# A change to a kernel

A Trainium2 kernel in raw Bass for eight cores. Each change is traced through the code before it is run; then its result is given, and at the end why.

## The inputs

From the reference program:

~~~python
D_MODEL = 1024
BATCH = 8
SEQ = 4096
DEPTH = 1
MEM_LEN = 256
HG_HEADS = 4
HG_KEY_DIM = 128
HG_VAL_DIM = 128
HG_KW = HG_HEADS * HG_KEY_DIM
HG_VW = HG_HEADS * HG_VAL_DIM
HG_CHUNK = 64
ATT_Q_HEADS = 8
ATT_KV_HEADS = 2
ATT_GROUP = ATT_Q_HEADS // ATT_KV_HEADS
ATT_HEAD_DIM = 64
ATT_QW = ATT_Q_HEADS * ATT_HEAD_DIM
ATT_KVW = ATT_KV_HEADS * ATT_HEAD_DIM
WINDOW = 128
ATT_BLOCK = 128
ROPE_THETA = 500000.0
ROT_DIM = ATT_HEAD_DIM // 4
MEM_HEADS = 4
MEM_HEAD_DIM = D_MODEL // MEM_HEADS
D_FF = 2816
CONV_WIDTH = 3
NORM_EPS = 1e-6
IN_SPLITS = (HG_KW, HG_KW, HG_KW, HG_VW, HG_VW, ATT_QW, ATT_KVW, ATT_KVW, D_MODEL, D_MODEL)
IN_COLS = sum(IN_SPLITS)
SPLIT_IDX = [int(c) for c in np.cumsum(IN_SPLITS)[:-1]]
def setup_inputs(seed: int = 0) -> dict:
    key = jax.random.key(seed)
    ks = jax.random.split(key, 24)
    def nrm(k, shape, scale):
        return jax.random.normal(k, shape, jnp.float32) * scale
    def gain(k, shape):
        return 1.0 + 0.02 * jax.random.normal(k, shape, jnp.float32)
    L, D = DEPTH, D_MODEL
    return {
        'x': nrm(ks[0], (BATCH, SEQ, D), 1.0),
        'mem': nrm(ks[1], (BATCH, MEM_LEN, D), 1.0),
        'positions': jnp.broadcast_to(jnp.arange(SEQ, dtype=jnp.int32), (BATCH, SEQ)),
        'norm_mix': gain(ks[2], (L, D)),
        'w_in': nrm(ks[3], (L, D, IN_COLS), D ** -0.5),
        'lower_bounds': nrm(ks[4], (2, L + 1, HG_KW), 0.5),
        'hg_norm': gain(ks[5], (L, HG_VW)),
        'attn_sink': nrm(ks[6], (L, ATT_Q_HEADS), 0.5),
        'w_br_rec': nrm(ks[7], (L, HG_VW, D), HG_VW ** -0.5),
        'w_br_att': nrm(ks[8], (L, ATT_QW, D), ATT_QW ** -0.5),
        'w_mix_out': nrm(ks[9], (L, D, D), D ** -0.5),
        'norm_mem': gain(ks[10], (L, D)),
        'norm_mem_kv': gain(ks[11], (L, D)),
        'w_mem_q': nrm(ks[12], (L, D, D), D ** -0.5),
        'w_mem_kv': nrm(ks[13], (L, D, 2 * D), D ** -0.5),
        'w_mem_o': nrm(ks[14], (L, D, D), D ** -0.5),
        'norm_ffn': gain(ks[15], (L, D)),
        'w_up': nrm(ks[16], (L, D, 2 * D_FF), D ** -0.5),
        'conv_w': nrm(ks[17], (L, CONV_WIDTH, D_FF), CONV_WIDTH ** -0.5),
        'conv_b': nrm(ks[18], (L, D_FF), 0.01),
        'w_down': nrm(ks[19], (L, D_FF, D), D_FF ** -0.5),
        'final_norm': gain(ks[20], (D,)),
    }
~~~

## The kernel

This version passes the check below. Parts that the changes do not touch are left out, as marked.

~~~python
import numpy as np
import concourse.bass as bass
import concourse.mybir as mybir
from concourse.bass_utils import run_bass_kernel_spmd
F32 = mybir.dt.float32
BF16 = mybir.dt.bfloat16
I32 = mybir.dt.int32
AF = mybir.ActivationFunctionType
ALU = mybir.AluOpType
D = 1024
KC = 8
T = 512
C = 64
NCH = T // C
# ... lines 15 to 21 left out
PIECE = 2048
NA = 4
NB = 3
# ... lines 25 to 60 left out
def build_wall(inp):
# ... lines 62 to 70 left out
    add(_f_tiles(np.concatenate([ka, _partner(ka, 2)], axis=1)))
# ... lines 72 to 77 left out
    qa = w_in[:, 2560:3072]
    qa_t, qp_t = _f_tiles(pair(qa)), _f_tiles(pair(_partner(qa, 8)))
    add(np.stack([qa_t, qp_t], axis=2))
# ... lines 81 to 90 left out
    add(np.concatenate([wu, wg], axis=2))
# ... lines 92 to 137 left out
class Lane:
    def __init__(self, eng):
        self.e = eng
        self.passed = {}
    def wait_ge(self, sem, n):
        if n > self.passed.get(sem, 0):
# ... lines 144 to 159 stand in the diff
            y = [("sc", NT - 1, p) for p in range(5)]
        else:
            y = [("up", ti - 1, j) for j in range(JF)] + [("dn", ti - 1, j) for j in range(8)]
        if ti >= 2:
            order.append(("finS", ti - 2))
        if ti == NT:
# ... lines 166 to 172 stand in the diff
                  "Y", ("m", ti, 2), ("m", ti, 3), "Y", ("m", ti, 4), ("m", ti, 5), "Y", ("m", ti, 6), ("m", ti, 7), "Y",
                  ("wo", ti, 0), ("wo", ti, 1), ("nmS", ti), "Y", ("nmM", ti), "Y", "Y", ("mq", ti, 0), ("mq", ti, 1), "Y",
                  ("mh", ti, 0), ("mh", ti, 1), "Y", ("mh", ti, 2), "Y", ("mh", ti, 3), ("mh", ti, 4), "Y",
                  ("mo", ti, 0), ("mo", ti, 1), ("nfS", ti), "Y", ("nfM", ti)]
        for st in stages:
            if st == "Y":
                order += [y.pop(0)] if y else []
            elif st[0] != "finM" or ti >= 2:
                order.append(st)
        order += y
    order += [("finS", NT - 1), ("ep", 0), ("finM", NT - 1), ("epS", 0), ("epM", 0)]
    return order
def build_program(SEQ):
    nc = bass.Bass("TRN2", target_bir_lowering=False)
    NT = SEQ // T
# ... lines 188 to 208 left out
    def sb(name, shape, dt):
        return nc.alloc_sbuf_tensor("sb_" + name, shape, dt)
# ... lines 211 to 227 left out
    KmT = sb("KmT", [128, 8, MEM], BF16)
    Vm = sb("Vm", [128, 2, D], BF16)
    WR = sb("WR", [128, (NA + NB) * PIECE], BF16)
    vtok = sb("vtok", [128, 4, 512], BF16)
# ... lines 232 to 237 stand in the diff
    PT = sb("PT", [128, 6, 512], BF16)
    oatok = sb("oatok", [128, 2, 512], BF16)
    dsm = sb("dsm", [128, 2, 8], F32)
    la = sb("la", [128, 4, NCH], F32)
    lbt = sb("lbt", [128, 4, NCH], F32)
    lg = sb("lg", [128, 4, NCH], F32)
    gam = sb("gam", [128, 2, 4, NCH], F32)
# ... lines 245 to 250 left out
    PS = [nc.alloc_psum_tensor(f"ps{i}", [128, 512], F32) for i in range(8)]
    sems = {}
    def S(name):
        if name not in sems:
            sems[name] = nc.alloc_semaphore("s_" + name)
        return sems[name]
# ... lines 257 to 262 left out
    def pr(name, a, b):
        off, _ = pidx[name]
# ... lines 265 to 267 left out
    nbuf = lambda idx: nA if idx % 2 == 0 else nF
# ... lines 269 to 282 left out
    order = stage_order(NT)
    where = {st: i for i, st in enumerate(order)}
    assert len(where) == len(order)
    norm_no = {}
    for st in order:
        if st[0][-1] == "M":
            norm_no[st[0][:-1], st[1]] = len(norm_no)
    nq = lambda kind, t: norm_no[kind, t]
    def squares_home(kind, k):
        if kind in ("n1", "nk"):
            return MGb[:, 4 + k, :] if k < 4 else XF[:, 14 + k, :]
# ... lines 294 to 301 stand in the diff
        return p if u >= 8 else 3 - p
    sc_no, pt_no = {}, {}
    for a in range(NBLK):
        for kv in range(2):
            for s in range(3):
                if 0 <= a - 1 + s < NBLK:
                    sc_no[a, kv, s] = len(sc_no) + 1
                    if s != 1:
                        pt_no[a, kv, s] = len(pt_no) + 1
    blocks_of = lambda a: [s for s in range(3) if 0 <= a - 1 + s < NBLK]
    sc_end = lambda ti: sc_no[4 * ti + 3, 1, 2 if 4 * ti + 4 < NBLK else 1] if ti >= 0 else 0
    bank_of = {}
    loads = {"A": [], "B": []}
    freed = {"A": [], "B": []}
    nslots = {"A": NA, "B": NB}
    def pe_program():
        pe = Lane(nc.tensor)
        PE = nc.tensor
        at = {"pos": 0, "X": 0, "Y": 0}
        bank_free = {}
        def take(ring, key, sem, n):
            b = (4 if ring == "X" else 0) + at[ring] % 4
            at[ring] += 1
            if b in bank_free:
                pe.wait_ge(*bank_free[b])
            bank_free[b] = (sem, n)
            bank_of[key] = b
            return PS[b]
        def weights(ring, name, sem, n, pos=None):
            m = len(loads[ring])
            loads[ring].append(name)
            freed[ring].append((sem, n, at["pos"] if pos is None else pos))
            slot = m % nslots[ring]
            pe.wait_ge(S(f"r{ring}{slot}"), 16 * (m // nslots[ring] + 1))
            o = (slot if ring == "A" else NA + slot) * PIECE
            return WR[:, o:o + PIECE]
        def project(ps, w, o, rhs, N=T, nk=KC, q=None):
            for k in range(nk):
                if q is not None:
                    pe.wait_ge(S("nrm"), 8 * q + k + 1)
                mm = PE.matmul(ps[:, 0:N], w[:, o + k * 128:o + k * 128 + 128], rhs(k), start=(k == 0), stop=(k == nk - 1))
            return mm
        def norm_M(kind, t):
            q = nq(kind, t)
            N = MEM if kind == "nk" else 1 if kind == "ep" else T
            ps = take("Y" if kind in ("fin", "ep") else "X", ("ms", q), S("rs"), 2 * q + 1)
# ... lines 348 to 351 left out
        def fz(u):
            if u < 8:
                pe.wait_ge(S("w_fzb"), 16)
            else:
# ... lines 356 to 362 stand in the diff
                    o, n, q = hd % 2 * 1024, nA, None
                ps = take("X", ("fz", u, hd), S("th"), 4 * u + hd + 1)
                project(ps, w, o, lambda k: n[:, k, :], q=q).then_inc(S("fz"), 1)
        def qr(u):
            pe.wait_ge(S("w_qr"), 16)
# ... lines 368 to 374 stand in the diff
            for blk in range(4):
                ps = take("X", ("ir", u, blk), S("vt"), 4 * u + blk + 1)
                for k in range(KC):
                    mm = PE.matmul(ps[:, :], n[:, k, blk * 128:(blk + 1) * 128], WR[:, 8192 + k * 512:8704 + k * 512],
                                   start=(k == 0), stop=(k == KC - 1))
                mm.then_inc(S("ir"), 1)
        def kv(u):
            pe.wait_ge(S("w_ka"), 16)
            n = nbuf(u)
            for i in range(2):
                ps = take("X", ("r", u, i), S("rt"), 2 * u + i + 1)
                project(ps, WR[:, 12288:14336], i * 1024, lambda k: n[:, k, :]).then_inc(S("qa"), 1)
            pe.wait_ge(S("w_va"), 16)
            ps = take("X", ("va", u), S("vst"), u + 1)
            for blk in range(4):
                for k in range(KC):
                    mm = PE.matmul(ps[:, blk * 128:(blk + 1) * 128], n[:, k, blk * 128:(blk + 1) * 128], VAW[:, k * 128:(k + 1) * 128],
                                   start=(k == 0), stop=(k == KC - 1))
            mm.then_inc(S("va"), 1)
        def mk(i):
            pe.wait_ge(S("mkl"), 16 * (i + 1))
            pe.wait_ge(S("nrm"), 8 * nq("nk", 0) + 8)
# ... lines 397 to 405 left out
            mm.then_inc(S("mk"), 1)
        def kT(u):
# ... lines 408 to 410 left out
            for half in range(2):
                ps = take("X", ("kT", u, half), S("ktok"), 2 * u + half + 1)
                psb = ps[:, :].bitcast(BF16)
                for b in range(2):
                    blk = 2 * half + b
                    for hd in range(4):
                        mm = PE.transpose(psb[:, (b * 4 + hd) * 128:(b * 4 + hd + 1) * 128], kt[:, 4 + hd, blk * 128:(blk + 1) * 128], cb("ident"))
                mm.then_inc(S("kT"), 1)
        def scan_out(u, p):
            pi, qt, v = pair_of(u, p), scan_home(u), vt_home(u)
            o_done = (S("obc"), 4 * u + p + 1) if u < 8 else (S("osum"), 4 * (u - 8) + p + 1)
            pso = take("Y" if u < 8 else "X", ("o", u, p), *o_done)
            pe.wait_ge(S("atm"), 4 * u + p + 1)
            first = 8 * u + 2 * p
            for hd in range(4):
                h = slice(hd * 128, (hd + 1) * 128)
                PE.matmul(pso[:, h], v[:, pi, h], ATm[:, p % 2, h], start=True, stop=False)
                for n in (first, first + 1):
                    if n in (0, 64):
# ... lines 430 to 436 stand in the diff
            if p > 0:
                scan_out(u, p - 1)
            if p == 4:
                return
            ring = "Y" if u < 8 else "X"
            pi, kq, v = pair_of(u, p), scan_home(u), vt_home(u)
            psA = take(ring, ("A", u, p), S("atm"), 4 * u + p + 1)
# ... lines 444 to 450 left out
                pe.wait_ge(S("vt"), 4 * u + 4)
            else:
                pe.wait_ge(S("vld"), 16 * (u - 7))
# ... lines 454 to 460 stand in the diff
                mm.then_inc(S("Up"), 1)
        def q(ti, half):
            for j in (2 * half, 2 * half + 1):
                r = 8 + 4 * ti + j
                w = weights("A", f"q{j}", S("qa"), 2 * r + 2)
                for i in range(2):
                    ps = take("X", ("r", r, i), S("rt"), 2 * r + i + 1)
                    project(ps, w, i * 1024, lambda k: nA[:, k, :]).then_inc(S("qa"), 1)
        def gr(ti):
            for hd in range(4):
                if hd % 2 == 0:
                    w = weights("A", f"gr{hd // 2}", S("gr"), 4 * ti + hd + 2)
                ps = take("X", ("gr", ti, hd), S("sgr"), 4 * ti + hd + 1)
                project(ps, w, hd % 2 * 1024, lambda k: nA[:, k, :]).then_inc(S("gr"), 1)
        def att(ti, k, kvh):
            rows = slice(64 * kvh, 64 * kvh + 64)
            if 1 <= k <= 4:
                a = 4 * ti + k - 1
                po = take("X", ("po", a, kvh), S("od"), 3 * (2 * a + kvh) + 3)
                pe.wait_ge(S("vwld"), 16 * (ti + 1))
                ss = blocks_of(a)
                for s in ss:
                    pe.wait_ge(S("pexp"), sc_no[a, kvh, s])
                    if s != 1:
                        pe.wait_ge(S("pt"), pt_no[a, kvh, s])
# ... lines 486 to 506 left out
        def og1(ti):
# ... lines 508 to 512 left out
        def m(ti, j):
            e = 8 * ti + j
            if j % 2 == 0:
                mg["a"] = weights("A", f"mg{3 * (j // 2)}", S("mga"), e + 1)
            wg = mg["a"] if j % 2 == 0 else mg["b"]
            ps = take("X", ("gr_", e), S("sgg"), 2 * e + 1)
            project(ps, wg, j % 2 * 1024, lambda k: nA[:, k, :]).then_inc(S("mgr"), 1)
            if j % 2:
                mg["c"] = weights("A", f"mg{3 * (j // 2) + 2}", S("ya"), e + 1)
            ps = take("X", ("ga_", e), S("sgg"), 2 * e + 2)
            project(ps, mg["a"] if j % 2 == 0 else mg["c"], 0 if j % 2 else 1024, lambda k: nA[:, k, :]).then_inc(S("mga"), 1)
            if j % 2 == 0:
                mg["b"] = weights("A", f"mg{3 * (j // 2) + 1}", S("mgr"), e + 2, where["m", ti, j + 1])
            wb, o = (mg["c"], 1024) if j % 2 else (mg["b"], 0)
            ps = take("X", ("yr", e), S("mg"), 3 * e + 1)
            pe.wait_ge(S("og"), 4 * ti + 4)
            project(ps, wb, o, lambda k: XA[:, OG + k, :], nk=4).then_inc(S("yr"), 1)
            ps = take("X", ("ya", e), S("mg"), 3 * e + 2)
            pe.wait_ge(S("oac"), 4 * ti + 4)
            project(ps, wb, o + 512, lambda k: XA[:, OA + k, :], nk=4).then_inc(S("ya"), 1)
        def wo(ti, half):
            pe.wait_ge(S("mg"), 24 * ti + 24)
            for j in range(4 * half, 4 * half + 4):
                if j % 2 == 0:
                    w = weights("A", f"wo{j // 2}", S("wo"), 8 * ti + j + 2)
                ps = take("X", ("wo", 8 * ti + j), S("h1"), 8 * ti + j + 1)
                project(ps, w, j % 2 * 1024, lambda k: XA[:, k, :]).then_inc(S("wo"), 1)
        def mq(ti, half):
# ... lines 541 to 545 left out
        def mh(ti, h):
# ... lines 547 to 568 left out
        def mo(ti, half):
# ... lines 570 to 599 left out
        stage = {"n1M": lambda t: norm_M("n1", t), "nkM": lambda t: norm_M("nk", t), "nmM": lambda t: norm_M("nm", t),
# ... lines 601 to 607 left out
    def act_program():
        ac = Lane(nc.scalar)
        act = nc.scalar.activation
        copy = nc.scalar.copy
        eps = sm[:, 48:49]
        def norm_S(kind, t):
            q = nq(kind, t)
            N = MEM if kind == "nk" else 1 if kind == "ep" else T
# ... lines 616 to 636 left out
        def norm_M(kind, t):
            q = nq(kind, t)
            N = MEM if kind == "nk" else 1 if kind == "ep" else T
# ... lines 640 to 645 left out
        def an(idx):
# ... lines 647 to 649 left out
        def fz(u):
            ac.wait_ge(S("kt"), 4 * u)
            if u > 8:
                ac.wait_ge(S("og"), 4 * (u - 8))
                ac.wait_ge(S("msk"), 8 * nq("nf", u - 9) + 8)
            for hd in range(4):
                ac.wait_ge(S("fz"), 4 * u + hd + 1)
                act(TH[:, hd, :], PS[bank_of["fz", u, hd]][:, :], AF.Tanh, scale=0.5).then_inc(S("th"), 1)
        def qr(u):
            for hd in range(4):
                ac.wait_ge(S("qr"), 4 * u + hd + 1)
                ac.wait_ge(S("sqd"), 4 * u + hd - 1)
                act(MG[:, hd % 2, :], PS[bank_of["qr", u, hd]][:, :], AF.Tanh, scale=0.5).then_inc(S("qs"), 1)
        def e1(u):
            d = 1 if u < 8 else 0
            ac.wait_ge(S("smv"), 4)
            ac.wait_ge(S("init"), 1)
            ac.wait_ge(S("kt"), 4 * u)
            ac.wait_ge(S("zz"), u - 8)
            if u >= 10:
                ac.wait_ge(S("msk"), 8 * nq("fin", u - 10) + 8)
            for hd in range(4):
                c = d * 4 + hd
                ac.wait_ge(S("th"), 4 * u + hd + 1)
                act(LF[:, hd, 1:T + 1], TH[:, hd, :], AF.Ln, scale=sm[:, 8 + c:9 + c], bias=sm[:, 16 + c:17 + c]).then_inc(S("lf"), 1)
        def e2(u):
            sign = 1.0 if u < 8 else -1.0
            ac.wait_ge(S("hv"), hv_base(u + 1))
            act(LF[:, :, 1:T + 1], BQ[:, :, :], AF.Exp, scale=sign).then_inc(S("ex"), 1)
# ... lines 679 to 685 stand in the diff
            ac.wait_ge(S("hgo"), 4 * (u - 1))
            v = vt_home(u)
            for blk in range(4):
                ac.wait_ge(S("ir"), 4 * u + blk + 1)
                copy(v[:, blk, :], PS[bank_of["ir", u, blk]][:, :]).then_inc(S("vt"), 1)
        def kv(u):
            ac.wait_ge(S("init"), 1)
            ac.wait_ge(S("vwst"), 16 * u)
            ac.wait_ge(S("va"), u + 1)
            copy(Vw[:, 0:4, :, 0:64], PS[bank_of["va", u]][:, :].rearrange("p (b g c) -> p b g c", b=4, g=2)).then_inc(S("vst"), 1)
        def mk(i):
            ac.wait_ge(S("mk"), i + 1)
            psr = PS[bank_of["mk", i]][:, :].rearrange("p (a b) -> p a b", a=2)
            if i < 4:
                copy(KmT[:, 2 * i:2 * i + 2, :], psr).then_inc(S("mkc"), 1)
            else:
                copy(Vm[:, :, 256 * (i - 4):256 * (i - 3)], psr).then_inc(S("mkc"), 1)
        def kT(u):
            ac.wait_ge(S("Up"), 8 * u)
            ac.wait_ge(S("ogm"), 4 * (u - 8))
            for half in range(2):
                ac.wait_ge(S("kT"), 2 * u + half + 1)
                psb = PS[bank_of["kT", u, half]][:, :].bitcast(BF16)
                copy(ktok[:, 2 * half:2 * half + 2, :], psb.rearrange("p (b n) -> p b n", b=2)).then_inc(S("ktok"), 1)
        def sc(u, p):
# ... lines 711 to 724 stand in the diff
                ac.wait_ge(S(f"obst{g % 3}"), 16 * (g // 3))
                copy(cF[:, g % 3, :], PS[bank_of["o", u, p - 1]][:, :]).then_inc(S("obc"), 1)
            if p > 0 and u >= 8:
                g = 4 * (u - 8) + p - 1
                ac.wait_ge(S("osum"), g + 1)
                ac.wait_ge(S("Up"), 8 * u + 2 * p)
                act(ktok[:, p - 1, :], TH[:, p - 1, :], AF.Square).then_inc(S("ogq"), 1)
        def gr(ti):
            ac.wait_ge(S("ro"), 8 + 4 * ti + 4)
            for hd in range(4):
                ac.wait_ge(S("gr"), 4 * ti + hd + 1)
                act(MG[:, hd, :], PS[bank_of["gr", ti, hd]][:, :], AF.Tanh, scale=0.5).then_inc(S("grt"), 1)
        def att(ti, k, kvh):
            if k <= 3:
                a = 4 * ti + k
                ac.wait_ge(S("pv"), 2 * (a - 1) + kvh + 1)
                for s in blocks_of(a):
                    i = sc_no[a, kvh, s]
                    ac.wait_ge(S("sc"), i)
                    act(PT[:, kvh * 3 + s, :], PS[bank_of["sc", a, kvh, s]][:, :], AF.Exp, scale=0.125).then_inc(S("pexp"), 1)
            if kvh == 1 and k >= 2:
                a = 4 * ti + k - 2
                ac.wait_ge(S("mo"), 8 * ti)
                ac.wait_ge(S("oT"), a + 1)
                psb = PS[bank_of["oT", a]][:, :].bitcast(BF16)
                copy(XA[:, OA:OA + 4, (k - 2) * 128:(k - 1) * 128], psb[:, 0:512].rearrange("p (a b) -> p a b", a=4)).then_inc(S("oac"), 1)
        def og1(ti):
# ... lines 752 to 757 left out
        def m(ti, j):
            e = 8 * ti + j
            ac.wait_ge(S("sgr"), 4 * ti + 4)
            ac.wait_ge(S("mg"), 3 * e - 3)
            for i, name in ((0, "mgr"), (1, "mga")):
                ac.wait_ge(S(name), e + 1)
                act(MG[:, 2 * (j % 2) + i, :], PS[bank_of[("gr_", "ga_")[i], e]][:, :], AF.Tanh, scale=0.5).then_inc(S("sgg"), 1)
        def mq(ti, half):
# ... lines 766 to 769 left out
        def mh(ti, h):
# ... lines 771 to 808 left out
        stage = {"n1M": lambda t: norm_M("n1", t), "nkM": lambda t: norm_M("nk", t), "nmM": lambda t: norm_M("nm", t),
# ... lines 810 to 817 left out
    def dve_program():
        ve = Lane(nc.vector)
        V = nc.vector
        tt, ts, stt = V.tensor_tensor, V.tensor_scalar, V.scalar_tensor_tensor
        tcopy = V.tensor_copy
        def norm_M(kind, t):
            q = nq(kind, t)
            N = MEM if kind == "nk" else 1 if kind == "ep" else T
# ... lines 826 to 851 left out
        def an(idx):
# ... lines 853 to 858 left out
            for s, ph in ((0, "phase_c"), (1, "phase_s")):
                tb = rot[:, s, :]
                ve.wait_ge(S("rp"), b)
                ts(tb, pf, cs("invf"), cs(ph), ALU.mult, ALU.add).then_inc(S("rp"), 1)
                ve.wait_ge(S("rp"), b + 1)
                ts(nint, tb, float(1.0 / (2 * np.pi)), None, ALU.mult).then_inc(S("rp"), 1)
                ve.wait_ge(S("rp"), b + 2)
                tcopy(nf, nint).then_inc(S("rp"), 1)
                ve.wait_ge(S("rp"), b + 3)
                stt(tb, nf, float(-2 * np.pi), tb, ALU.mult, ALU.add).then_inc(S("rp"), 1)
# ... lines 869 to 871 left out
        def rope(r, t1, t2, dst):
            ve.wait_ge(S("ro"), r - 1)
            for i, t in ((0, t1), (1, t2)):
                ve.wait_ge(S("qa"), 2 * r + i + 1)
                tt(t, PS[bank_of["r", r, i]][:, :], rot[:, i, :], ALU.mult).then_inc(S("rt"), 1)
            ve.wait_ge(S("rt"), 2 * r + 2)
            tt(dst, t1, t2, ALU.add).then_inc(S("ro"), 1)
        def kv(u):
            ve.wait_ge(S("sin"), 2 * u + 2)
            ve.wait_ge(S("rp"), 11 * u + 11)
            ve.wait_ge(S("kwst"), 16 * u)
            rope(u, PTf[:, 0, :], PTf[:, 1, :], KTw[:, 0:T])
        def qr(u):
            ve.wait_ge(S(f"sqst{u % 2}"), 16 * (u // 2))
            ve.wait_ge(S("qt"), 4 * (u - 1))
# ... lines 887 to 893 stand in the diff
            for hd in range(4):
                ve.wait_ge(S("lf"), 4 * u + hd + 1)
                if u < 8:
                    V.tensor_tensor_scan(BQ[:, hd, :], LF[:, hd, 0:T], cs("m01"), 0.0, ALU.add, ALU.mult).then_inc(S("cs"), 1)
                else:
                    V.tensor_tensor_scan(BQ[:, hd, :], cs("m01"), LF[:, hd, 1:T + 1], 0.0, ALU.mult, ALU.add).then_inc(S("cs"), 1)
            ve.wait_ge(S("cs"), 4 * u + 4)
            ve.wait_ge(S("lg"), 3 * u)
            bq = chunks(BQ[:, :, :])
            b = hv_base(u)
            if u < 8:
                tcopy(lbt[:], bq[:, :, :, MID]).then_inc(S("hv"), 1)
                tt(la[:], bq[:, :, :, C - 1], bq[:, :, :, MID], ALU.subtract).then_inc(S("hv"), 1)
                ve.wait_ge(S("hv"), b + 2)
                tt(la[:], la[:], chunks(LF[:, :, 1:T + 1])[:, :, :, C - 1], ALU.add).then_inc(S("hv"), 1)
                ref = lbt
            else:
                tcopy(la[:], bq[:, :, :, MID]).then_inc(S("hv"), 1)
                tt(lbt[:], bq[:, :, :, C - 1], bq[:, :, :, MID], ALU.subtract).then_inc(S("hv"), 1)
                ve.wait_ge(S("hv"), b + 2)
                ref = la
            tt(bq, bq, ref[:].unsqueeze(3).to_broadcast([128, 4, NCH, C]), ALU.subtract).then_inc(S("hv"), 1)
            ve.wait_ge(S("hv"), hv_base(u + 1))
            ve.wait_ge(S("gam"), u)
            if u < 8:
                tt(lg[:, :, 0:NCH - 1], la[:, :, 0:NCH - 1], lbt[:, :, 1:NCH], ALU.add).then_inc(S("lg"), 1)
                tt(lg[:, :, NCH - 1:NCH], la[:, :, NCH - 1:NCH], carry[:, 1, :].unsqueeze(2), ALU.add).then_inc(S("lg"), 1)
                ve.wait_ge(S("lg"), 3 * u + 2)
                tcopy(carry[:, 1, :].unsqueeze(2), lbt[:, :, 0:1]).then_inc(S("lg"), 1)
            else:
                tt(lg[:, :, 1:NCH], la[:, :, 1:NCH], lbt[:, :, 0:NCH - 1], ALU.add).then_inc(S("lg"), 1)
                tt(lg[:, :, 0:1], la[:, :, 0:1], carry[:, 0, :].unsqueeze(2), ALU.add).then_inc(S("lg"), 1)
                ve.wait_ge(S("lg"), 3 * u + 2)
                tcopy(carry[:, 0, :].unsqueeze(2), lbt[:, :, NCH - 1:NCH]).then_inc(S("lg"), 1)
        def e3(u):
# ... lines 929 to 933 left out
            for hd in range(4):
                stt(home[:, 4 + hd, :], TH[:, hd, :], -1.0, LF[:, hd, 1:T + 1], ALU.add, ALU.mult).then_inc(S("kt"), 1)
# ... lines 936 to 940 left out
            for hd in range(4):
                c = d * 4 + hd
                stt(home[:, hd, :], home[:, sq_row(u) + hd, :], sm[:, 40 + c:41 + c], BQ[:, hd, :], ALU.mult, ALU.mult).then_inc(S("qt"), 1)
        def sc(u, p):
            if p > 0 and u >= 8:
# ... lines 946 to 949 left out
                tt(TH[:, p - 1, :], PS[bank_of["o", u, p - 1]][:, :], BQ[:, p - 1, :], ALU.add).then_inc(S("osum"), 1)
# ... lines 951 to 956 left out
            tt(ATm[:, p % 2, :].rearrange("p (h t) -> p h t", h=4), PS[bank_of["A", u, p]][:, :].rearrange("p (h t) -> p h t", h=4),
               mask.unsqueeze(1).to_broadcast([128, 4, 128]), ALU.mult).then_inc(S("atm"), 1)
            ve.wait_ge(S("gam"), u + 1)
            for ci in (2 * p, 2 * p + 1):
# ... lines 961 to 976 stand in the diff
            else:
                ve.wait_ge(S("sqd"), 32)
                ve.wait_ge(S("msk"), 8 * nq("n1", NT - 1) + 8)
# ... lines 980 to 982 left out
            for j in (2 * half, 2 * half + 1):
                r = 8 + 4 * ti + j
                rope(r, MG[:, 2 * (r % 2), :], MG[:, 2 * (r % 2) + 1, :], XA[:, QR + j, :])
        def gr(ti):
            ve.wait_ge(S("sc"), sc_end(ti))
            for hd in range(4):
                ve.wait_ge(S("grt"), 4 * ti + hd + 1)
                stt(XA[:, QR + hd, :], MG[:, hd, :], 1.0, PS[bank_of["gr", ti, hd]][:, :], ALU.add, ALU.mult).then_inc(S("sgr"), 1)
        def att(ti, k, kvh):
            if 1 <= k <= 4:
# ... lines 993 to 996 left out
                ve.wait_ge(S("pv"), 2 * a + kvh + 1)
                ve.wait_ge(S("lb"), 2)
                pv = PS[bank_of["po", a, kvh]][:, 0:260].rearrange("p (h c) -> p h c", c=65)
                tt(dsm[:, 0, hs].unsqueeze(2), pv[:, :, 64:65], sm[:, 24 + 4 * kvh:28 + 4 * kvh].unsqueeze(2), ALU.add).then_inc(S("od"), 1)
                ve.wait_ge(S("od"), b + 1)
                V.reciprocal(dsm[:, 1, hs], dsm[:, 0, hs]).then_inc(S("od"), 1)
# ... lines 1003 to 1014 left out
        def og1(ti):
# ... lines 1016 to 1018 left out
        def og2(ti):
# ... lines 1020 to 1025 left out
        def m(ti, j):
            e = 8 * ti + j
            ve.wait_ge(S("hgo"), 4 * (8 + ti) + 4)
            for i, (n, y) in enumerate((("yr", "yr"), ("ya", "ya"))):
                t = MG[:, 2 * (j % 2) + i, :]
                ve.wait_ge(S("sgg"), 2 * e + i + 1)
                ve.wait_ge(S(n), e + 1)
                stt(t, t, 1.0, PS[bank_of[y, e]][:, :], ALU.add, ALU.mult).then_inc(S("mg"), 1)
            ve.wait_ge(S("mg"), 3 * e + 2)
            tt(XA[:, j, :], MG[:, 2 * (j % 2), :], MG[:, 2 * (j % 2) + 1, :], ALU.add).then_inc(S("mg"), 1)
        def wo(ti, half):
            h = hp(ti)
            if ti == 0:
                ve.wait_ge(S("xl1"), 64)
            else:
                ve.wait_ge(S(f"xp{(ti + 1) % 2}"), 16 * ((ti + 1) // 2))
            for j in range(4 * half, 4 * half + 4):
                ve.wait_ge(S("wo"), 8 * ti + j + 1)
                stt(h[:, j, H0:H0 + T], PS[bank_of["wo", 8 * ti + j]][:, :], 0.5, h[:, j, H0:H0 + T], ALU.mult, ALU.add).then_inc(S("h1"), 1)
        def mh(ti, h):
# ... lines 1046 to 1058 left out
        def mo(ti, half):
# ... lines 1060 to 1108 left out
        def ep(_):
            edges(NT)
            ve.wait_ge(S("bnd"), 4 * NT + 4)
            tt(bt[:, 0, :], bnd[:, 0, :], cwh[:, 66:88], ALU.add).then_inc(S("actl"), 1)
            tcopy(bnd[:, 1, :], ucar[:, (NT - 1) % 2, :]).then_inc(S("actl"), 1)
            ve.wait_ge(S("actt"), 1)
            ve.wait_ge(S("actl"), 2)
            stt(bnd[:, 0, :], bt[:, 1, :], 1.0, bt[:, 0, :], ALU.add, ALU.mult).then_inc(S("actl"), 1)
            ve.wait_ge(S("actl"), 3)
            tt(actl[:], bnd[:, 0, :], bnd[:, 1, :], ALU.mult).then_inc(S("actl"), 1)
            h = hp(NT - 1)
            for j in range(8):
                ve.wait_ge(S("dn"), 8 * NT + j + 1)
                w = h[:, j, H0 + T - 1:H0 + T]
                tt(w, w, PS[bank_of["dn", 8 * NT + j]][:, 0:1], ALU.add).then_inc(S("h3"), 1)
        ve.wait_ge(S("par"), 16)
        lbr = pr("lb_raw", 0, 16).rearrange("p (d s h) -> p d s h", d=2, s=2)
        tt(sm[:, 32:40].rearrange("p (d h) -> p d h", d=2), lbr[:, :, 0, :], lbr[:, :, 1, :], ALU.subtract).then_inc(S("smv"), 1)
        ve.wait_ge(S("lb"), 1)
        ts(sm[:, 8:16], sm[:, 0:8], -0.25, 0.25, ALU.mult, ALU.add).then_inc(S("smv"), 1)
        ts(sm[:, 16:24], sm[:, 0:8], 0.25, 0.75, ALU.mult, ALU.add).then_inc(S("smv"), 1)
        ve.wait_ge(S("smv"), 3)
        ts(sm[:, 40:48], sm[:, 8:16], float(-0.5 * 128 ** -0.5), None, ALU.mult).then_inc(S("smv"), 1)
        ts(sm[:, 49:53], pr("hgn", 0, 4), 0.5, None, ALU.mult)
        ts(cwh[:], pr("conv", 0, 88), 0.5, None, ALU.mult).then_inc(S("cwh"), 1)
        ve.wait_ge(S("smv"), 4)
        ve.wait_ge(S("cwh"), 1)
        ve.wait_ge(S("con"), 16)
# ... lines 1137 to 1143 stand in the diff
                stage[st[0]](*st[1:])
    def pool_program():
        po = Lane(nc.gpsimd)
        G = nc.gpsimd
        dma = G.dma_start
        casts = [[(a, min(a + CAST, g1)) for a in range(g0, g1, CAST)] for g0, g1 in zip([wcast0] + wbounds, wbounds)]
# ... lines 1150 to 1168 stand in the diff
                sq_load(0)
                kv_load(0)
                x_load(1)
        def n_load(ti):
            po.wait_ge(S("nst0"), 64)
            po.wait_ge(S("nst1"), 64)
            po.wait_ge(S("va"), 8)
            po.wait_ge(S("mq"), 8 * ti)
            dma(out=nA[:], in_=nts_d[ti]).then_inc(S("nld"), 16)
        def v_load(ti):
            po.wait_ge(S("vst0"), 64)
            po.wait_ge(S("vst1"), 64)
            po.wait_ge(S("hgo"), 28 if ti == 0 else 4 * (8 + ti))
            dma(out=vtok[:], in_=vs_d[ti]).then_inc(S("vld"), 16)
        def sq_load(ti):
            po.wait_ge(S("sqst0"), 64)
            po.wait_ge(S("sqst1"), 64)
            po.wait_ge(S("mss"), 8 * ti)
            dma(out=XA[:, 0:4, :], in_=sqs_d[ti]).then_inc(S("sqld"), 16)
        def kv_load(ti):
            po.wait_ge(S("kwst"), 16 * NT)
            po.wait_ge(S("vwst"), 16 * NT)
            po.wait_ge(S("sc"), sc_end(ti - 1))
            po.wait_ge(S("pv"), 8 * ti)
# ... lines 1193 to 1196 left out
        def x_load(ti):
            if ti == 1:
                po.wait_ge(S("nrm"), 8 * nq("n1", NT - 2) + 8)
            else:
                po.wait_ge(S(f"st{(ti + 1) % 2}"), 16 * (ti // 2))
                po.wait_ge(S("hcar"), ti - 1)
            dma(out=hp(ti)[:, :, H0:H0 + T], in_=x_d[:, :, ti * T:(ti + 1) * T]).then_inc(S(f"xp{(ti + 1) % 2}"), 16)
        def halo(ti):
            if ti + 1 < NT:
                po.wait_ge(S("h2"), 8 * ti + 8)
                if ti > 0:
                    po.wait_ge(S(f"st{ti % 2}"), 16 * ((ti - 1) // 2 + 1))
                G.tensor_copy(hp(ti + 1)[:, :, H0 - 1:H0], hp(ti)[:, :, H0 + T - 1:H0 + T]).then_inc(S("hcar"), 1)
        def finM(t):
            po.wait_ge(S("nrm"), 8 * nq("fin", t) + 8)
# ... lines 1212 to 1214 left out
            if t + 2 < NT:
                x_load(t + 2)
                halo(t + 1)
        def epM(_):
            po.wait_ge(S("nrm"), 8 * nq("ep", 0) + 8)
            dma(out=out_d[:, :, SEQ - 32:SEQ], in_=hp(NT - 1)[:, :, H0 + T - 32:H0 + T]).then_inc(S("stl"), 16)
            po.wait_ge(S("st0"), 16 * (NT // 2))
            po.wait_ge(S("st1"), 16 * (NT // 2))
            po.wait_ge(S("stl"), 16)
        def kT(u):
            if u >= 8:
                ti = u - 8
                for b in range(3):
                    po.wait_ge(S(f"obst{b}"), 16 * len(range(b, 4 * NT, 3)))
# ... lines 1229 to 1239 stand in the diff
            if u >= 8 and p == 4 and u + 1 < 2 * NT:
                v_load(u - 7)
# ... lines 1242 to 1247 stand in the diff
        def nfM(ti):
            if ti == 0:
                halo(0)
        dma(out=conb[:], in_=con_d[:, NCON:NCON + NCONB]).then_inc(S("conb"), 16)
        G.memset(sm[:, 48:49], EPS)
        G.memset(hT[1][:, :, H0 - 1:H0], 0.0)
        G.memset(gcar[:], 0.0)
        G.memset(ucar[:], 0.0)
# ... lines 1256 to 1268 stand in the diff
    def sp_program():
        sp = Lane(nc.sync)
# ... lines 1271 to 1277 stand in the diff
                    s, n, st = first[ring][m]
                    free = (S(s), n, where[st])
                else:
                    free = freed[ring][m - nslots[ring]]
                at_stage.setdefault(free[2], []).append((ring, m, name, free))
        def ring_loads(pos):
            for ring, m, name, free in at_stage.get(pos, []):
                g = wgroup[name]
                n = -(-(wbounds[g] - (wbounds[g - 1] if g else wcast0)) // CAST)
                sp.wait_ge(S(f"wall{g}"), 16 * n)
                sp.wait_ge(free[0], free[1])
                slot = m % nslots[ring]
                o = (slot if ring == "A" else NA + slot) * PIECE
                dma(out=WR[:, o:o + PIECE], in_=wscr_d[:, widx[name]:widx[name] + PIECE]).then_inc(S(f"r{ring}{slot}"), 16)
        def x_load(idx):
            t0 = (NT - 1 - idx) * T
            dma(out=hT[idx % 2][:, :, H0:H0 + T], in_=x_d[:, :, t0:t0 + T]).then_inc(S(f"xl{idx % 2}"), 16)
        def pos_load(idx):
            t0 = (NT - 1 - idx) * T
            dma(out=posi, in_=pos_d[:, t0:t0 + T].partition_broadcast(128)).then_inc(S("pos"), 16)
        def n1M(idx):
            sp.wait_ge(S("nrm"), 8 * nq("n1", idx) + 8)
            dma(out=nts_d[NT - 1 - idx], in_=nbuf(idx)[:]).then_inc(S(f"nst{idx % 2}"), 16)
            if idx + 2 < NT:
                x_load(idx + 2)
        def an(idx):
            sp.wait_ge(S("sin"), 2 * idx + 2)
            dma(out=rot_d[NT - 1 - idx], in_=rot[:]).then_inc(S("rost"), 16)
            if idx + 1 < NT:
                sp.wait_ge(S("rp"), 11 * idx + 1)
                pos_load(idx + 1)
        def qr(u):
            sp.wait_ge(S("sqd"), 4 * u + 4)
            dma(out=sqs_d[NT - 1 - u], in_=scan_home(u)[:, 8:12, :]).then_inc(S(f"sqst{u % 2}"), 16)
        def ir(u):
            sp.wait_ge(S("vt"), 4 * u + 4)
            dma(out=vs_d[NT - 1 - u], in_=vt_home(u)).then_inc(S(f"vst{u % 2}"), 16)
        def kv(u):
            t0 = (NT - 1 - u) * T
            sp.wait_ge(S("ro"), u + 1)
            dma(out=k_d[:, t0:t0 + T], in_=KTw[:, 0:T]).then_inc(S("kwst"), 16)
            b0 = (NT - 1 - u) * 4
            sp.wait_ge(S("vst"), u + 1)
            dma(out=v_d[:, b0 * 2 * VW:(b0 + 4) * 2 * VW], in_=Vw[:, 0:4]).then_inc(S("vwst"), 16)
        def sc(u, p):
            if u < 8 and p > 0:
# ... lines 1324 to 1334 stand in the diff
            if st[0] in stage:
                stage[st[0]](*st[1:])
            ring_loads(pos)
# ... lines 1338 to 1350 left out
def kernel(**inputs):
    inp = {k: np.asarray(v) for k, v in inputs.items()}
    x = inp["x"].astype(np.float32, copy=False)
    B, SEQ, _ = x.shape
# ... lines 1355 to 1369 left out
~~~

## The check

Each version is built for the chip and then run in the instruction-level simulator with its race detector on. The run must end, and the outputs must be finite and agree with the reference within bounds. A version can fail by a data race, a semaphore race, a deadlock, NaN or inf, wrong values, a read of memory that it has not written, or a refusal by the build. The simulator fills memory that was never written with NaN and refuses most reads of bytes that still belong to an earlier tile. The race detector takes semaphore waits and drains, with what follows from them, as order. Queue order serves between TensorE's matmuls and transposes, except in the row-tile case below; on another engine it does not order a compute instruction's write after an earlier compute instruction's read, whatever the distance. It also counts as data races, when nothing orders them, two engines on one PSUM bank and 32-partition quadrant, reads included; two matmuls from different row tiles of one tiling mode into one bank and quadrant; and two Pool instructions in which different Q7 cores both read or both write the same 16 partitions, the cores being counted from each operand's start partition. A wait on an engine's compute instruction covers its earlier compute instructions. Most reads of SBUF or PSUM bytes last written under another tensor's name are refused, padding included.

## Change 1, to the kernel above

~~~diff
--- before.py
+++ after.py
@@ -144,16 +144,21 @@
             self.e.wait_ge(sem, n)
             self.passed[sem] = n
 def stage_order(NT):
-    order = [("n1S", 0), ("n1M", 0), ("nkS", 0), ("nkM", 0), ("an", 0)]
+    order = [("n1S", 0), ("n1M", 0), ("an", 0)]
     for i in range(NT):
         y = [("sc", i - 1, p) for p in range(5)] if i else []
-        for name in ("fz", "sc", "qr", "e1", "sc", "ir", "e2", "sc", "n1S", "kv", "an", "n1M", "e3", "sc", "kT", "sc", "mk"):
+        for name in ("qr", "kT", "sc", "fz", "e1", "sc", "ir", "nk", "e1s", "kv", "sc", "e2", "n1S", "an", "sc", "e3", "n1M", "sc", "mk"):
             if name == "sc":
                 order += [y.pop(0)] if y else []
+            elif name == "kT":
+                order += [("kT", i - 1)] if i else []
+            elif name == "nk":
+                order += [("nkS", 0), ("nkM", 0)] if i == 0 else []
             elif name in ("n1S", "n1M", "an"):
                 order += [(name, i + 1)] if i + 1 < NT else []
             else:
                 order.append((name, i))
+    order.append(("kT", NT - 1))
     for ti in range(NT + 1):
         u = NT + ti
         if ti == 0:
@@ -166,7 +171,7 @@
             order += [y.pop(0), ("finM", ti - 2)] + y
             break
         at = lambda k, kv: ("at", ti, k, kv)
-        stages = [("fz", u), ("finM", ti - 2), "Y", ("q", ti, 0), "Y", ("e1", u), ("q", ti, 1), "Y", ("e2", u), at(0, 0), "Y",
+        stages = [("fz", u), ("finM", ti - 2), "Y", ("q", ti, 0), "Y", ("e1", u), ("e1s", u), ("q", ti, 1), "Y", ("e2", u), at(0, 0), "Y",
                   at(0, 1), ("e3", u), "Y", at(1, 0), at(1, 1), "Y", ("kT", u), at(2, 0), "Y", ("sc", u, 0), at(2, 1), "Y",
                   at(3, 0), ("sc", u, 1), "Y", at(3, 1), "Y", ("sc", u, 2), at(4, 0), at(4, 1), "Y", ("gr", ti), at(5, 1),
                   "Y", ("sc", u, 3), "Y", ("sc", u, 4), "Y", ("og1", ti), "Y", ("og2", ti), "Y", ("m", ti, 0), ("m", ti, 1),
@@ -232,6 +237,7 @@
     ktok = sb("ktok", [128, 4, 512], BF16)
     ATm = sb("ATm", [128, 2, 512], BF16)
     U = sb("U", [128, 4, 128], F32)
+    Vs = sb("Vs", [128, 4, 128], F32)
     S16 = sb("S16", [128, 2, 4, 128], BF16)
     KTw = sb("KTw", [128, 6 * 128], BF16)
     Vw = sb("Vw", [128, 6, 2, VW], BF16)
@@ -294,8 +300,8 @@
         return (LFb if kind in ("fin", "ep") else THb)[:, k, 0:T]
     def hv_base(u):
         return 4 * u if u < 8 else 32 + 3 * (u - 8)
-    def s16_count(n, hd):
-        return 4 * (n - 1 if n < 64 else n - 2) + hd + 1
+    def decay_no(n):
+        return n if n < 64 else n - 1
     def chunk_of(u, ci):
         return ci if u >= 8 else NCH - 1 - ci
     def pair_of(u, p):
@@ -356,7 +362,7 @@
                 pe.wait_ge(S("nld"), 16 * (u - 7))
             for hd in range(4):
                 if u < 8:
-                    w, o, n, q = WR[:, 0:4096], hd * 1024, nbuf(u), nq("n1", u)
+                    w, o, n, q = WR[:, 0:4096], hd * 1024, nbuf(u), None
                 else:
                     if hd % 2 == 0:
                         w = weights("A", f"fzf{hd // 2}", S("fz"), 4 * u + hd + 2)
@@ -368,7 +374,7 @@
             n = nbuf(u)
             for hd in range(4):
                 ps = take("X", ("qr", u, hd), S("sqd"), 4 * u + hd + 1)
-                project(ps, WR[:, 4096:8192], hd * 1024, lambda k: n[:, k, :]).then_inc(S("qr"), 1)
+                project(ps, WR[:, 4096:8192], hd * 1024, lambda k: n[:, k, :], q=nq("n1", u)).then_inc(S("qr"), 1)
         def ir(u):
             pe.wait_ge(S("w_ir"), 16)
             n = nbuf(u)
@@ -430,7 +436,7 @@
                         continue
                     c = chunk_of(u, n % 8)
                     o = hd * 128 + 64 * (c % 2)
-                    pe.wait_ge(S("s16"), s16_count(n, hd))
+                    pe.wait_ge(S("s16"), decay_no(n))
                     mm = PE.matmul(pso[:, o:o + 64], S16[:, n % 2, hd, :], qt[:, hd, c * C:(c + 1) * C], start=False, stop=n == first + 1)
             mm.then_inc(S("hgo"), 1)
         def sc(u, p):
@@ -454,7 +460,7 @@
             for ci in (2 * p, 2 * p + 1):
                 n = 8 * u + ci
                 p0 = 64 * (chunk_of(u, ci) % 2)
-                psU = take(ring, ("Up", n), S("U"), 4 * n + 4)
+                psU = take(ring, ("Up", n), S("U"), n + 1)
                 for hd in range(4):
                     mm = PE.matmul(psU[:, hd * 128:(hd + 1) * 128], ktok[p0:p0 + 64, pi, hd * 128:(hd + 1) * 128],
                                    v[p0:p0 + 64, pi, hd * 128:(hd + 1) * 128], start=True, stop=True)
@@ -679,7 +685,7 @@
             ac.wait_ge(S("ex"), 2 * u + 1)
             act(BQ[:, :, :], BQ[:, :, :], AF.Exp, scale=-sign).then_inc(S("ex"), 1)
             ac.wait_ge(S("lg"), 3 * u + 2)
-            ac.wait_ge(S("U"), 32 * (u - 1))
+            ac.wait_ge(S("V"), decay_no(8 * (u - 1) - 1) if u > 1 else 0)
             act(gam[:, u % 2], lg[:, :, :], AF.Exp).then_inc(S("gam"), 1)
         def ir(u):
             ac.wait_ge(S(f"vst{u % 2}"), 16 * (u // 2))
@@ -711,14 +717,11 @@
             if p < 4:
                 for ci in (2 * p, 2 * p + 1):
                     n = 8 * u + ci
-                    c = chunk_of(u, ci)
                     if n in (0, 64):
                         continue
-                    ac.wait_ge(S("gam"), u + 1)
                     ac.wait_ge(S("hgo"), n // 2)
-                    for hd in range(4):
-                        ac.wait_ge(S("U"), 4 * (n - 1) + hd + 1)
-                        act(S16[:, n % 2, hd, :], U[:, hd, :], AF.Copy, scale=gam[:, u % 2, hd, c:c + 1]).then_inc(S("s16"), 1)
+                    ac.wait_ge(S("V"), decay_no(n))
+                    copy(S16[:, n % 2], Vs[:, :, :]).then_inc(S("s16"), 1)
             if p > 0 and u < 8:
                 g = 4 * u + p - 1
                 ac.wait_ge(S("hgo"), g + 1)
@@ -887,7 +890,7 @@
             for hd in range(4):
                 ve.wait_ge(S("qs"), 4 * u + hd + 1)
                 stt(scan_home(u)[:, 8 + hd, :], MG[:, hd % 2, :], 1.0, PS[bank_of["qr", u, hd]][:, :], ALU.add, ALU.mult).then_inc(S("sqd"), 1)
-        def e1(u):
+        def e1s(u):
             ve.wait_ge(S("qt"), 4 * u)
             ve.wait_ge(S("osum"), 4 * (u - 8))
             ve.wait_ge(S("nrm"), 8 * nq("nk", 0) + 8)
@@ -961,16 +964,18 @@
                 n = 8 * u + ci
                 c = chunk_of(u, ci)
                 psU = PS[bank_of["Up", n]]
-                ve.wait_ge(S("Up"), n + 1)
-                for hd in range(4):
-                    if n in (0, 64):
-                        ve.wait_ge(S("s16"), s16_count(n - 1, 3) if n else 0)
-                        ve.wait_ge(S("U"), 4 * (n - 1) + hd + 1)
-                        tcopy(U[:, hd, :], psU[:, hd * 128:(hd + 1) * 128]).then_inc(S("U"), 1)
-                    else:
-                        ve.wait_ge(S("s16"), s16_count(n, hd))
-                        ve.wait_ge(S("U"), 4 * (n - 1) + hd + 1)
-                        stt(U[:, hd, :], U[:, hd, :], gam[:, u % 2, hd, c:c + 1], psU[:, hd * 128:(hd + 1) * 128], ALU.mult, ALU.add).then_inc(S("U"), 1)
+                psr = psU[:, :].rearrange("p (h v) -> p h v", h=4)
+                ve.wait_ge(S("U"), n)
+                if n in (0, 64):
+                    ve.wait_ge(S("V"), decay_no(n - 1) if n else 0)
+                    ve.wait_ge(S("Up"), n + 1)
+                    tcopy(U[:, :, :], psr).then_inc(S("U"), 1)
+                else:
+                    ve.wait_ge(S("s16"), decay_no(n) - 1)
+                    tt(Vs[:, :, :], U[:, :, :], gam[:, u % 2, :, c:c + 1].to_broadcast([128, 4, 128]), ALU.mult).then_inc(S("V"), 1)
+                    ve.wait_ge(S("V"), decay_no(n))
+                    ve.wait_ge(S("Up"), n + 1)
+                    tt(U[:, :, :], Vs[:, :, :], psr, ALU.add).then_inc(S("U"), 1)
         def q(ti, half):
             if ti:
                 ve.wait_ge(S("rold"), 16 * ti)
@@ -1137,7 +1142,7 @@
         ve.wait_ge(S("init"), 1)
         stage = {"n1M": lambda t: norm_M("n1", t), "nkM": lambda t: norm_M("nk", t), "nmM": lambda t: norm_M("nm", t),
                  "nfM": lambda t: norm_M("nf", t), "finM": lambda t: norm_M("fin", t), "epM": lambda t: norm_M("ep", t),
-                 "an": an, "qr": qr, "e1": e1, "e3": e3, "kv": kv, "sc": sc, "q": q, "gr": gr, "at": att, "og1": og1, "og2": og2,
+                 "an": an, "qr": qr, "e1s": e1s, "e3": e3, "kv": kv, "sc": sc, "q": q, "gr": gr, "at": att, "og1": og1, "og2": og2,
                  "m": m, "wo": wo, "mh": mh, "mo": mo, "up": up, "dn": dn, "ep": ep}
         for st in order:
             if st[0] in stage:
@@ -1150,19 +1155,32 @@
         todo = [(g, a, b) for g, part in enumerate(casts) for a, b in part]
         def direct(name, n, dst):
             dma(out=dst, in_=wall_d[:, widx[name]:widx[name] + n]).then_inc(S(f"w_{name}"), 16)
-        def some_casts(n):
-            for _ in range(min(n, len(todo))):
+        def cast(sem, n):
+            if todo:
+                po.wait_ge(sem, n)
                 g, a, b = todo.pop(0)
                 dma(out=wscr_d[:, a:b], in_=wall_d[:, a:b]).then_inc(S(f"wall{g}"), 16)
+        def qr(i):
+            if i > 0:
+                cast(S("qr"), 4 * i + 1)
+        def ir(i):
+            cast(S("ir"), 4 * i + 1)
+        def kv(i):
+            if i % 2:
+                cast(S("qa"), 2 * i + 1)
+        def m(ti, j):
+            if ti == 0:
+                cast(S("mgr"), j + 1)
+        def wo(ti, half):
+            if ti == 0:
+                cast(S("wo"), 4 * half + 1)
         def mk_load(i):
             po.wait_ge(S("mk"), i)
             dma(out=MK, in_=wall_d[:, widx[f"mk{i}"]:widx[f"mk{i}"] + PIECE]).then_inc(S("mkl"), 16)
         def mk(i):
             if i + 1 < NT:
                 mk_load(i + 1)
-                some_casts(5)
             else:
-                some_casts(len(todo))
                 n_load(0)
                 po.wait_ge(S("hgo"), 28)
                 v_load(0)
@@ -1229,11 +1247,15 @@
                 po.wait_ge(S("qt"), 4 * u + 4)
                 dma(out=BQ[:], in_=ob_d[4 * ti:4 * ti + 4].rearrange("q p n -> p q n")).then_inc(S("obld"), 16)
         def q(ti, half):
+            if ti == 0:
+                cast(S("qa"), 16 + 4 * half + 1)
             if half == 1 and ti + 1 < NT:
                 po.wait_ge(S("rost"), 16 * NT)
                 po.wait_ge(S("ro"), 8 + 4 * ti + 4)
                 dma(out=rot[:], in_=rot_d[ti + 1]).then_inc(S("rold"), 16)
         def att(ti, k, kvh):
+            if ti == 0 and k < 4:
+                cast(S("sc"), sc_no[k, kvh, 1])
             if k == 5 and ti + 1 < NT:
                 kv_load(ti + 1)
         def sc(u, p):
@@ -1242,6 +1264,9 @@
         def mq(ti, half):
             if half == 1 and ti + 1 < NT:
                 n_load(ti + 1)
+            if ti == 0 and half == 1:
+                while todo:
+                    cast(S("mq"), 8)
         def mh(ti, h):
             if h == 4 and ti + 1 < NT:
                 sq_load(ti + 1)
@@ -1256,13 +1281,13 @@
         G.memset(carry[:], 0.0)
         G.memset(LF[:, :, 0:1], 0.0)
         G.memset(Vw[:], 1.0).then_inc(S("init"), 1)
+        direct("qr", 4096, WR[:, 4096:8192])
         direct("fzb", 4096, WR[:, 0:4096])
-        direct("qr", 4096, WR[:, 4096:8192])
         direct("ir", 4096, WR[:, 8192:12288])
         direct("ka", 2048, WR[:, 12288:14336])
         direct("va", 1024, VAW)
         mk_load(0)
-        stage = {"mk": mk, "finM": finM, "epM": epM, "kT": kT, "q": q, "at": att, "sc": sc, "mq": mq, "mh": mh, "nfM": nfM}
+        stage = {"qr": qr, "ir": ir, "kv": kv, "m": m, "wo": wo, "mk": mk, "finM": finM, "epM": epM, "kT": kT, "q": q, "at": att, "sc": sc, "mq": mq, "mh": mh, "nfM": nfM}
         for st in order:
             if st[0] in stage:
                 stage[st[0]](*st[1:])
@@ -1271,7 +1296,7 @@
         dma = nc.sync.dma_start
         at_stage = {}
         first = {"A": [("fz", 32, ("fz", 7)), ("fz", 32, ("fz", 7)), ("qr", 32, ("qr", 7)), ("qr", 32, ("qr", 7))],
-                 "B": [("ir", 32, ("ir", 7)), ("ir", 32, ("ir", 7)), ("qa", 16, ("kv", 7))]}
+                 "B": [("ir", 32, ("mo", 0, 0)), ("ir", 32, ("mo", 0, 0)), ("qa", 16, ("mo", 0, 0))]}
         for ring in ("A", "B"):
             for m, name in enumerate(loads[ring]):
                 if m < nslots[ring]:
@@ -1324,11 +1349,13 @@
                 g = 4 * u + p - 1
                 sp.wait_ge(S("obc"), g + 1)
                 dma(out=ob_d[4 * (NT - 1 - u) + pair_of(u, p - 1)], in_=cF[:, g % 3, :]).then_inc(S(f"obst{g % 3}"), 16)
+        x_load(0)
         dma(out=par[:], in_=par_d).then_inc(S("par"), 16)
         dma(out=con[:], in_=con_d[:, 0:NCON]).then_inc(S("con"), 16)
-        x_load(0)
+        pos_load(0)
+        sp.wait_ge(S("xl0"), 16)
         dma(out=BQm, in_=mem_d).then_inc(S("memld"), 16)
-        pos_load(0)
+        sp.wait_ge(S("nrm"), 8)
         x_load(1)
         stage = {"n1M": n1M, "an": an, "qr": qr, "ir": ir, "kv": kv, "sc": sc}
         for pos, st in enumerate(order):
~~~

### Trace

1. Inventory, in diff order.
 - `stage_order`: opening list loses nk. Phase 1 becomes qr, kT(i-1), sc, fz, e1, sc, ir, nk (i=0), e1s, kv, sc, e2, n1S, an, sc, e3, n1M, sc, mk, with a trailing kT(7). Phase 2 gains `("e1s", u)`.
 - New f32 `Vs`, 2048 bytes per partition.
 - `s16_count` becomes `decay_no`; semaphores U and s16 count one per chunk, and V is new.
 - PE: the `nrm` wait moves from fz to qr; `Up` banks are released by U >= n+1; scan_out waits for s16 >= decay_no(n).
 - ACT: gam's write waits on V; S16 becomes one copy of Vs.
 - DVE: e1 is renamed e1s; the state update is split into Vs = U*gam and U = Vs + psum.
 - Pool: casts spread over stages; qr weights load first.
 - SP: first B loads move to `("mo", 0, 0)`; opening loads are reordered, with waits on xl0 and nrm.

2. Stage order. Phase 1 lists "sc" five times, so y = sc(i-1, 0..4) empties each trip. Trip 0 has neither sc nor kT. Trip 1 is qr(1), kT(0), sc(0,0). Trip 7 puts kT(6) before sc(6,0), and kT(7) follows mk(7), before the ti=0 list that pops sc(7,*). Each kT(u) precedes its sc(u,0). On ACT, in phase 1 kT(u) waits Up >= 8u, all readers of ktok through u-1, and those sit in earlier stages. Norm numbers stay n1(0)=0, nk=1, n1(1)=2, so constants built from nq do not move.

3. Does fz read nbuf before normalization? It now has q=None, but qr(u) comes first on PE and waits nrm up to 8q+8 through `8 * q + k + 1`, k=0..7. That closes it. The last phase 1 reader of nbuf is still kv, with va. The wait in DVE's norm_M is left out.

4. decay_no: n=1 gives 1, n=63 gives 63, n=65 gives 64, n=127 gives 126. Chunks 0 and 64 skip V and s16, so the counts match increments one for one.

5. DVE hazards on U and Vs. n=0: tcopy after Up >= 1, U becomes 1. n=1: U >= 1 and s16 >= 0, then Vs is written and V=1; V >= 1 and Up >= 2, then U is written and U=2. n=2: `ve.wait_ge(S("U"), n)` covers the add that read Vs, and s16 >= 1 covers ACT's copy of chunk 1. So both readers of Vs are ordered before the overwrite. n=64: V >= 63 covers the last reader of U, U >= 64 the last writer. n=65: s16 >= 63 covers the copy of chunk 63. The VectorE drain does not make same-engine read-after-write safe by the Trainium skill; here both dependent pairs carry semaphores.

6. S16. ACT waits hgo >= n//2 before writing slot n%2. Its earlier reader is chunk n-2, in pair n//2 - 1, whose hgo value is n//2. For n=9: slot 1, reader chunk 7, hgo 4; exact. PE waits s16 >= decay_no(n) before reading. Chunks 0 and 64 are skipped on both sides.

7. gam. ACT writes slot u%2 after V >= decay_no(8(u-1)-1). For u=2 that is V >= 7, the last use at u=0; for u=9, V >= 63; for u=10, chunk 71, V >= 70. Only DVE's Vs products read gam now, and they come after gam >= u+1. ACT's dropped gam wait goes with its dropped read.

8. Can scan waits form a cycle? In sc(u,p) PE's scan_out(u,p-1) needs s16 from ACT's sc(u,p-1). ACT's S16 copy for 2p needs that scan_out and V(2p). V(2p+1) needs S16 of 2p, already reachable. Ring Y takes A, Up, Up, then o, so o keeps one bank; it is freed by the obc of the preceding stage. No edge points to a later stage.

9. PSUM. An Up bank is read only by the U tcopy or add, which increments U to n+1, the value in take. The add has one PSUM input, within VectorE's limit of one. The gam slice is [128,4,1], broadcast to [128,4,128], matching U and Vs. S16[:, n%2] and Vs are both [128,4,128].

10. e1 apart from e1s. ACT e1 overwrites LF after kt >= 4u, which follows the reads of LF by DVE's e1s and e3 for u-1. DVE e1s overwrites BQ after qt >= 4u. At i=0 BQ holds mem: `ve.wait_ge(S("nrm"), 8 * nq("nk", 0) + 8)` closes that, and nk stands before e1s in the list. nk's squares use MGb rows 4 to 7, MG rows 2 and 3 if MGb is its bf16 view, while qr uses MG 0 and 1. Rows XF 18 to 21 and nk's destination lie in left-out code; phase 1 stages run during nk-to-mk use in later trips too.

11. nrm >= 8 needs par, con and x tile 0, all issued earlier, plus Pool's independent conb load and memsets. No cycle appears.

12. Does a later cast starve the weight ring? SP at qr(7) loads q0 and q1, and at fz(7) fzf0 and fzf1, each after its `wall{g}`. By Pool's qr(7) there are 7+7+3 = 17 casts, waiting only on PE counts. Should SP sit at fz(7), PE can still go on: obc in sc(6,1..3) needs stores from sc(5,*), issued before. ir(7) and kv(7) can add two casts. Then q can give 2, att 8, m 8, wo 2: up to 39, and any remainder runs at mq(0,1). The old code did up to 35 before its final batch. CAST and wbounds are left out, so exact group boundaries cannot be counted.

13. Pool cast waits: qa 17 and 21 in q(0,*) are reached by rows r=8 and r=10; sc_no[k,kvh,1] is reached in att(0,k,kvh); mq >= 8 at mq(0,1). Each names PE work of its own stage. Pool's v_load(0) needs vst from SP ir(7), and kv_load(0) kwst from kv(7); neither store waits on those loads.

14. B loads at mo(0,0) come after Pool has drained its list, by mq(0,1) at the latest. Their slots' old readers are covered by ir >= 32 and qa >= 16. up and dn, the visible Y work, start at ti=1. Which calls take ring B is left out.

15. `Vs` adds 2 KiB per partition; the total cannot be formed because many allocations are left out.

16. Weighing. No printed line yields a race, a count mismatch or a stale read. The riskiest new access is the overwrite of single-buffered Vs under ACT's copy, closed by `ve.wait_ge(S("s16"), decay_no(n) - 1)`. Remaining doubts are a ring deadlock through hidden cast groups, and hidden scratch aliases under the reordered stages. The forecast is a pass.

Verdict before the run: it passes the check (chance of passing: 78 in 100).

### Result

The version passed the check. It also gave the right result on a Trainium2 chip.

## Why change 1 passed

A near version deadlocked:

~~~text
DeadlockException: Deadlock detected!
simulate(): machine quiescent with 5 timeline(s) still parked — deadlock:
  Core 0: ACT waits for DVE, DVE waits for ACT.
  Core 0: ACT is stuck at I-16705 (EventSemaphore, just before kernel.py:689): s_V (Sem201) is 6 and must be >= 7. DVE I-21117 (TensorTensor, kernel.py:975) would add 1, but comes 1 instruction after I-21116, where DVE is stuck; 119 more instructions would add to it.
  Core 0: DVE is stuck at I-21116 (EventSemaphore, just before kernel.py:975): s_s16 (Sem132) is 5 and must be >= 6. ACT I-16722 (TensorCopy, kernel.py:724) would add 1, but comes 17 instructions after I-16705, where ACT is stuck; 120 more instructions would add to it.
[cut]
~~~

From that version to this one:

~~~diff
--- before.py
+++ after.py
@@ -686,5 +686,5 @@
             act(BQ[:, :, :], BQ[:, :, :], AF.Exp, scale=-sign).then_inc(S("ex"), 1)
             ac.wait_ge(S("lg"), 3 * u + 2)
-            ac.wait_ge(S("V"), decay_no(8 * u - 1) if u else 0)
+            ac.wait_ge(S("V"), decay_no(8 * (u - 1) - 1) if u > 1 else 0)
             act(gam[:, u % 2], lg[:, :, :], AF.Exp).then_inc(S("gam"), 1)
         def ir(u):
@@ -1297,5 +1297,5 @@
         at_stage = {}
         first = {"A": [("fz", 32, ("fz", 7)), ("fz", 32, ("fz", 7)), ("qr", 32, ("qr", 7)), ("qr", 32, ("qr", 7))],
-                 "B": [("ir", 32, ("ir", 7)), ("ir", 32, ("ir", 7)), ("qa", 16, ("kv", 7))]}
+                 "B": [("ir", 32, ("mo", 0, 0)), ("ir", 32, ("mo", 0, 0)), ("qa", 16, ("mo", 0, 0))]}
         for ring in ("A", "B"):
             for m, name in enumerate(loads[ring]):
~~~

ACT's wait before it writes `gam` is where this could most easily have broken: `ac.wait_ge(S("V"), decay_no(8 * (u - 1) - 1) if u > 1 else 0)`. It must cover the old readers of slot `u%2` without naming work that ACT itself still has to feed.

The near version asked for `decay_no(8 * u - 1)`, which is 7 at u=1. In that trip `e2` stands after `sc(0,2)` and before `sc(0,3)`. V=7 belongs to chunk 7 of `sc(0,3)`, and DVE first runs `ve.wait_ge(S("s16"), decay_no(n) - 1)`, that is 6. ACT's copy of chunk 6 supplies that count, in its own `sc(0,3)`, behind `e2`. The message shows this ring: `s_V` is 6 and needs 7 at I-16705, `s_s16` is 5 and needs 6 at I-21116, and the missing copy I-16722 comes 17 instructions after I-16705. The other line that differs has no part in this ring: it moves ring B's first loads, which in the near version stand at `ir(7)` and `kv(7)`, six trips later.

The passing line asks nothing at u=1 and V >= 7 at u=2, when all of `sc(0,*)` lies one trip back. It is still enough: slot `u%2` was last read by chunk 8(u-1)-1, of pass u-2. The rule comes from the code (two gam slots, in-order ACT program), and the message confirms it.

The trace in hindsight. The forecast was right. Step 7 came nearest to deciding: its 7, 63 and 70 recount, and they show that the gam slot is safe to overwrite. It did not ask whether ACT at `e2` could wait for that count without blocking itself. Step 8, which looked for cycles, left this wait out; added to it, the wait points at least one trip back, so its conclusion stands.

Steps 12, 14 and 15 left cast groups, ring B users and the space total open; the pass settles that the build fits and that this version does not stop there. Step 10's view of BQ as the home of mem, and its scratch aliases, rested on left-out lines; step 11's list of what the first norm needs did too.

To carry over. When stages are reordered and an engine's wait guards a double-buffered tile, check that the count covers the slot's last reader two passes back, and that every step the waiting engine itself takes towards that count lies before the wait in its own program.
